# A change to a kernel

A Trainium2 kernel in raw Bass. Each change is traced through the code before it is run; then its result is given, and at the end why.

## The inputs

From the reference program:

~~~python
D_MODEL = 1024
BATCH = 1
SEQ = 256
DEPTH = 2
HEAD_DIM = 64
ROPE_THETA = 10000.0
Q_BLOCK = 128
LN_EPS = 1e-5
A_HEADS = 4
A_KV_RANK = 128
A_IDX_HEADS = 4
A_IDX_DIM = 64
A_TOPK_MAX = 256
B_HEADS = 4
B_BLOCK = 256
B_TOPK_BLOCKS = 3
C_HEADS = 8
C_KV_HEADS = 2
C_WINDOW = 128
N_BRANCH = 3
A_W = A_HEADS * HEAD_DIM
B_W = B_HEADS * HEAD_DIM
C_W = C_HEADS * HEAD_DIM
MIX_W = A_W + B_W + C_W
IN_SIZES = (A_W, A_KV_RANK, A_IDX_HEADS * A_IDX_DIM, A_IDX_DIM, A_IDX_HEADS,
            B_W, B_W, B_W,
            C_W, C_KV_HEADS * HEAD_DIM, C_KV_HEADS * HEAD_DIM,
            N_BRANCH * D_MODEL)
N_IN = sum(IN_SIZES)
N_EXPERTS = 16
N_GROUPS = 4
EXPERTS_PER_GROUP = N_EXPERTS // N_GROUPS
TOP_K = 2
D_EXPERT = 512
DN_ALPHA = (2 * DEPTH) ** 0.25
DN_BETA = (8 * DEPTH) ** -0.25
CHUNK = 64
N_BRANCHES = 3
BRANCH_WIDTH = 512
SB_HEADS = 8
SB_HEAD_DIM = BRANCH_WIDTH // SB_HEADS
CONV_CHANNELS = BRANCH_WIDTH
CONV_WIDTH = 31
GLA_HEADS = 4
GLA_GATE_RANK = 16
def setup_inputs(seed=0):
    out = dict(first_inputs(seed))
    for name, value in second_inputs(seed + 1).items():
        if name != "x":
            out[name + "_2"] = value
    return out
def setup_inputs(seed=0):
    import zlib
    import numpy as np
    out = dict(_drawn_inputs(seed))
    spreads = {}
    factors = {'c_sinks': 4.986, 'conv_ln_b_2': 4.765, 'gla_b_alpha_2': 8.0}
    for name, (base, spread) in spreads.items():
        noise = np.random.default_rng([zlib.crc32(name.encode()), seed]).standard_normal(out[name].shape)
        drawn = base * np.exp(spread * noise) if base else spread * noise
        out[name] = __import__('jax').numpy.asarray(drawn.astype(out[name].dtype))
    for name, factor in factors.items():
        out[name] = (out[name] * factor).astype(out[name].dtype)
    return out
~~~

## The kernel

This version passes the check below. Parts that the changes do not touch are left out, as marked.

~~~python
from contextlib import ExitStack
import concourse.bass as bass
from concourse import mybir
F32 = mybir.dt.float32
F32R = mybir.dt.float32r
I32 = mybir.dt.int32
ALU = mybir.AluOpType
ACT = mybir.ActivationFunctionType
AX = mybir.AxisListType
P = 128
DM = 1024
TT = 2
DEPTH = 2
DH = 64
# ... lines 15 to 27 left out
N_GATE = 3 * DM
# ... lines 29 to 35 left out
S_Q, S_K, S_V, CONV, L_Q, L_K, L_V, L_R, L_LR, GATE2 = 0, 512, 1024, 1536, 2560, 2816, 3072, 3584, 4096, 4112
# ... lines 37 to 56 left out
    def value(self, scale=1, more=0):
        v = self.const * scale + more
        for reg, step in self.terms:
            v = reg * (step * scale) + v
        return v
# ... lines 62 to 64 left out
    def slot(self, n):
        return self.const % n
def plan_mixer1():
    t, s, steps = 4 + 2, 0, []
    def step(kind, n_t=0, n_s=0, **more):
        nonlocal t, s
        steps.append(dict(kind=kind, t=t, s=s, **more))
        t, s = t + n_t, s + n_s
    def gate(n, half):
        step("gate", n=n, half=half)
    groups = [(1, 0), (1, 1), (2, 0), (2, 1), (3, 0), (3, 1), (0, 0), (0, 1)]
    def scores(i):
# ... lines 77 to 90 left out
    for i, (grp, tt) in enumerate(groups):
        here = dict(grp=grp, tt=tt, n=i)
        last = i == len(groups) - 1
# ... lines 94 to 109 left out
    for i, st in enumerate(steps):
# ... lines 111 to 121 left out
def plan_mixer2():
# ... lines 123 to 126 left out
    def step(kind, n_t=0, n_g=0, n_s=0, **more):
        nonlocal t, g, s
        steps.append(dict(kind=kind, t=t, g=g, s=s, **more))
        t, g, s = t + n_t, g + n_g, s + n_s
    def unit():
        k, (what, i, half) = next(units)
        if half == 0:
            fills[what, i] = g
        step("unit", n_g=2 * (half == 0), k=k, what=what, i=i, half=half, fill=fills[what, i])
    def hi():
        nonlocal n_hi
        step("hi", k=n_hi)
        n_hi += 1
    def lo():
        nonlocal n_lo
        step("lo", k=n_lo)
        n_lo += 1
    def take(n):
        nonlocal done
        step("taps", taps=(done, done + n))
        done += n
    def out(what, i):
        step(what + "_out", i=i, fill=fills[what, i])
    def group(kind, i):
        step(kind, n_t={"probs_t": 1 + groups[i][1], "values": 1}.get(kind, 0), n_s=(kind == "scores"),
             grp=groups[i][0], tt=groups[i][1], n=i)
    def plain(taps=0):
        unit()
        hi()
        lo()
        if taps:
            take(taps)
    plain()
    plain()
    out("proj", 1)
    step("conv_u")
    plain()
    step("taps_t", n_t=1)
    plain()
    step("conv_t", n_t=2)
    out("proj", 2)
    plain(3)
    plain(3)
    out("proj", 3)
    plain(3)
# ... lines 172 to 214 stand in the diff
    hi()
# ... lines 216 to 228 stand in the diff
    hi()
    step("gla_out", n_t=2)
    unit()
# ... lines 232 to 243 stand in the diff
    assert next(units, None) is None and done == TAPS and t == 36 and g == 30 and s == S_MIX2
    return steps, t
PLAN2, T_AFTER_MIX2 = plan_mixer2()
def shape_constants():
    import numpy as np
    i = np.arange(P)
# ... lines 250 to 252 left out
    earlier = np.where(k < q, 0.0, NEG)
    zero = np.zeros((P, P))
    inv = (np.float32(1.0) / (np.float32(10000.0) ** (np.arange(0, DH, 2, dtype=np.float32) / np.float32(DH)))).astype(np.float32)
    ang = np.arange(TT * P, dtype=np.float32)[:, None] * inv[None, :]
    cos, sin = np.cos(ang).astype(np.float32), np.sin(ang).astype(np.float32)
    rope = np.concatenate([cos, cos, -sin, sin], axis=1).reshape(TT, P, 4 * DH // 2)
    parts = {
# ... lines 260 to 270 left out
        "chunk_of": (q // 64 == np.arange(2)[None, :]) * 1.0,
    }
    at, n = {}, 0
    for name, a in parts.items():
        at[name] = (n, n + a.shape[1])
        n += a.shape[1]
    return np.concatenate([np.asarray(a, np.float32) for a in parts.values()], axis=1), at
def build(nc, d, const_at, stacks=2):
    d_const, out = d["shape_constants"], d["out_0_dram"]
    n_const = d_const.shape[1]
    with ExitStack() as ctx:
        def sb(name, shape, dt=F32, scope=ctx):
            return scope.enter_context(nc.sbuf_tensor(name, shape, dt))
        def sem(name):
            return ctx.enter_context(nc.semaphore(name))
        g_bank = [ctx.enter_context(nc.psum_tensor(f"g_bank{i}", [P, 512], F32)) for i in range(4)]
        t_bank = [ctx.enter_context(nc.psum_tensor(f"t_bank{i}", [P, 512], F32)) for i in range(2)]
# ... lines 288 to 295 left out
        gains = sb("gains", [P, 2, DM])
# ... lines 297 to 309 left out
        def c(name, a=0, b=None):
            lo, hi = const_at[name]
            return const[:, lo + a:(hi if b is None else lo + b)]
# ... lines 313 to 315 left out
        gate = sb("gate", [P, TT, N_GATE], scope=mix1)
# ... lines 317 to 326 left out
        probs_t = rot[:, :, DM:DM + 512].rearrange("p k (h q) -> p k h q", h=4)
# ... lines 328 to 374 left out
        proj = sb("proj", [P, TT, N_PROJ2], scope=mix2)
        gate2 = sb("gate2", [P, TT, N_GATE], scope=mix2)
        qk_t = sb("qk_t", [P, 8, TT * P], scope=mix2)
        logit = sb("logit", [P, 4, 256], scope=mix2)
        soft = sb("soft", [P, 4, 256], scope=mix2)
        probs_t2 = sb("probs_t2", [P, 2, 4, P], scope=mix2)
        conv_in = sb("conv_in", [P, 4, TAPS - 1 + TT * P], scope=mix2)
        conv_y = sb("conv_y", [P, 4, TT * P], scope=mix2)
        taps = sb("taps", [P, 4, 32], scope=mix2)
        lam = sb("lam", [P, 8], scope=mix2)
        mean_sq8 = sb("mean_sq8", [P, TT, 4], scope=mix2)
        mix_y = gate2[:, :, 0:DM]
        mix_junk = proj[:, 1, 3 * DM:4 * DM]
        gla_gain = proj[:, 0, CONV + 512:CONV + 1024]
        b_alpha = proj[:, 1, CONV + 512:CONV + 768]
        w_alpha = proj[0:16, 1, CONV + 768:CONV + 1024]
# ... lines 391 to 397 stand in the diff
        soft_heads = soft[:, :, :].rearrange("p (t a) n -> p t a n", t=2)
# ... lines 399 to 406 stand in the diff
        conv_tmp = gate2[:, 0, N_GATE - 2 * TT * P:N_GATE].rearrange("p (a n) -> p a n", a=2)
        ATTN2 = (0, 1536, 2048)
        mix2.close()
        const_in, x_in, small_in, gains_in, router_in, x_out = (
            sem(n) for n in ("const_in", "x_in", "small_in", "gains_in", "router_in", "x_out"))
        landed = [sem(f"landed{i}") for i in range(2 * RING)]
        fences = {e: sem(f"fence_{i}") for i, e in enumerate(
            (nc.sync.engine, nc.scalar.engine, nc.vector.engine, nc.tensor.engine, nc.gpsimd.engine))}
        credits = sem("credits")
        hi_ready, lo_ready, w_used = sem("hi_ready"), sem("lo_ready"), sem("w_used")
        g_free = [sem(f"g_free{i}") for i in range(4)]
        t_ready, s_ready, s_free = sem("t_ready"), sem("s_ready"), sem("s_free")
        t_free = [sem(f"t_free{i}") for i in range(2)]
        xt_hi_ready, xt_ready, x_ready = sem("xt_hi_ready"), sem("xt_ready"), sem("x_ready")
        qkv_ready, lat_t_ready, kv_lat_ready, rot_ready, rot_t_ready = (
            sem(n) for n in ("qkv_ready", "lat_t_ready", "kv_lat_ready", "rot_ready", "rot_t_ready"))
        kv_lat_done, returned = sem("kv_lat_done"), sem("returned")
        relu_ready, chosen_ready, max_ready, probs_ready, probs_t_ready, attn_ready = (
            sem(n) for n in ("relu_ready", "chosen_ready", "max_ready", "probs_ready", "probs_t_ready", "attn_ready"))
        gate_ready, merged_ready, var_ready, rstd_ready, out_ready, row_out = (
            sem(n) for n in ("gate_ready", "merged_ready", "var_ready", "rstd_ready", "out_ready", "row_out"))
        router_split, aff_ready, in_grp_ready, rounds_ready, onehot_ready, onehot_t_ready, comb_slot_ready = (
            sem(n) for n in ("router_split", "aff_ready", "in_grp_ready", "rounds_ready", "onehot_ready",
                             "onehot_t_ready", "comb_slot_ready"))
        xg_hi_ready, xg_ready, silu_ready, hid_ready, hid_hi_ready, hid_t_ready, y_hi_ready, y_ready = (
            sem(n) for n in ("xg_hi_ready", "xg_ready", "silu_ready", "hid_ready", "hid_hi_ready", "hid_t_ready",
                             "y_hi_ready", "y_ready"))
        (square_ready, normed_ready, up_silu_ready, ffn_hid_ready, ffn_hi_ready, ffn_t_ready, proj_ready, conv_u_ready,
         conv_in_ready, taps_ready, qk_t_ready, logit_ready, soft_ready, log_w_ready, stick_ready, probs_t2_ready,
         branch_ready, conv_y_ready, conv_mid_ready, lr_t_ready, alpha_in_ready, alpha_soft_ready, log_alpha_ready,
         gla_q_ready, decay_ready, k_dec_ready, state_ready, merged2_ready, gate2_ready, pad_ready, mixer_in, alpha_in) = (
            sem(n) for n in (
                "square_ready", "normed_ready", "up_silu_ready", "ffn_hid_ready", "ffn_hi_ready", "ffn_t_ready",
                "proj_ready", "conv_u_ready", "conv_in_ready", "taps_ready", "qk_t_ready", "logit_ready", "soft_ready",
# ... lines 441 to 447 stand in the diff
            return (2 * u.const + h) % (2 * RING)
        def half_of(ring, u, h):
            hs = half_slot(u, h)
            return ring[:, hs // 2, (hs % 2) * HALF:(hs % 2 + 1) * HALF]
        def unit_is_used(eng, u):
            eng.wait_ge(w_used, u.value(2, 2 * RING + 2))
        def half_is_split(u, h):
            nc.tensor.wait_ge(lo_ready, u.value(2, 2 * RING + 1 + h))
        def split_hi(u, h):
# ... lines 457 to 459 left out
            nc.scalar.activation(half_of(w_hi, u, h), half_of(w_raw, u, h), ACT.Copy).then_inc(hi_ready, 1)
# ... lines 461 to 469 left out
        def mm3(dst, a_hi, a_lo, b_hi, b_lo, first, last):
            nc.tensor.matmul(dst, a_hi, b_hi, start=first, stop=False)
            nc.tensor.matmul(dst, a_hi, b_lo, start=False, stop=False)
            return nc.tensor.matmul(dst, a_lo, b_hi, start=False, stop=last)
# ... lines 474 to 476 left out
        def t_wait(t):
            nc.tensor.wait_ge(t_free[t.slot(2)], t.turn(2).value(1, 1))
            return t_bank[t.slot(2)]
# ... lines 480 to 504 left out
        def act_xt(t, quads, batches=None):
            for i, (tt, kq) in enumerate(batches or xt_batches(range(TT), range(quads))):
                nc.scalar.wait_ge(t_ready, (t + i).value(1, 1))
                nc.scalar.activation(xt_hi[:, 4 * kq:4 * kq + 4, tt * P:(tt + 1) * P],
                                     t_bank[(t + i).slot(2)][:, :].rearrange("p (a b) -> p a b", a=4),
                                     ACT.Copy).then_inc(xt_hi_ready, 1)
        def dve_xt(t, n, quads, batches=None, each=False):
            for i, (tt, kq) in enumerate(batches or xt_batches(range(TT), range(quads))):
                nc.vector.wait_ge(xt_hi_ready, (n + i).value(1, 1))
                nc.vector.tensor_tensor(xt_lo[:, 4 * kq:4 * kq + 4, tt * P:(tt + 1) * P],
                                        t_bank[(t + i).slot(2)][:, :].rearrange("p (a b) -> p a b", a=4),
                                        xt_hi[:, 4 * kq:4 * kq + 4, tt * P:(tt + 1) * P].bitcast(F32),
                                        ALU.subtract).then_inc(t_free[(t + i).slot(2)], 1)
# ... lines 518 to 527 left out
        def layer_norm(src, dst, norm, gain, bias, gains_at, times=1):
# ... lines 529 to 538 left out
            for tt in range(TT):
# ... lines 540 to 544 left out
                dve.tensor_tensor(dst[:, tt, :], dst[:, tt, :], bias, ALU.add).then_inc(row_ready, 1)
# ... lines 546 to 570 left out
        def fence(eng):
            eng.sem_inc(fences[eng.engine], 1)
# ... lines 573 to 613 left out
        def _(sp):
            sp.dma_start(const[:, :], d_const).then_inc(const_in, 16)
            sp.dma_start(x[:, :, :], d["x"].rearrange("a (t p) n -> p (a t) n", p=P)).then_inc(x_in, 16)
            def load(u, src, n=512, k=4):
                s = u.slot(RING)
                dst = w_raw[:, s, :].rearrange("p (k n) -> p k n", k=k)[:, :, 0:n]
                for h in range(2):
# ... lines 621 to 624 left out
                    sp.dma_start(dst[:, a:a + k // 2, :], src[:, a:a + k // 2, :]).then_inc(landed[hs], 16)
                    sp.sem_inc(landed[hs], 16)
# ... lines 627 to 667 left out
            if stacks == 2:
# ... lines 669 to 707 left out
                for h in range(AHEAD):
                    sp.wait_ge(lo_ready, end.value(2, 1 + h))
                    sp.sem_inc(landed[half_slot(end, h)], 32)
# ... lines 711 to 718 left out
        def _(pool):
            pool.dma_start(w_router[:, :, :], d["router_w"].rearrange("(k p) n -> p k n", p=P)).then_inc(router_in, 16)
            pool.dma_start(b_router[:, :], d["router_b"].rearrange("(a n) -> a n", a=1).to_broadcast([P, NE])).then_inc(router_in, 16)
# ... lines 722 to 777 left out
        def _(act):
# ... lines 779 to 785 left out
            def experts(at_r, rnd):
                def run(part, g):
                    count = plus(At(0, (rnd, 16)), 0, g, 4)
                    for what, e, half, place in walk(part, at_r, g):
# ... lines 790 to 817 left out
                        else:
                            act.wait_ge(s_ready, plus(at_r["s"], 0, g, 1).value(1, 1))
                            act.activation(y_hi[:, bass.ds(g, 1), :], s_bank[:, :].unsqueeze(1), ACT.Copy).then_inc(y_hi_ready, 1)
# ... lines 821 to 823 left out
            with act.Fori(0, DEPTH) as l:
# ... lines 825 to 828 left out
                for blk in range(5):
# ... lines 830 to 833 left out
                    for tt in range(TT):
                        b = (f + (2 * blk + tt)).slot(4)
                        act.activation(qkv[:, tt, blk * 512:blk * 512 + n], g_bank[b][:, 0:n], ACT.Copy).then_inc(g_free[b], 1)
                    act.drain().then_inc(qkv_ready, 1)
                    if blk == 0:
                        for tt in range(TT):
                            act.wait_ge(t_ready, (t + (4 + tt)).value(1, 1))
                            act.activation(lat_t[:, tt, :], t_bank[tt][:, 0:P], ACT.Copy).then_inc(t_free[tt], 1)
# ... lines 842 to 845 left out
                    if blk == 4:
                        act.wait_ge(kv_lat_done, l + 1)
                        for tt in range(TT):
                            b = (f + (10 + tt)).slot(4)
                            act.activation(kv_lat[:, tt, :], g_bank[b][:, 0:P], ACT.Copy).then_inc(g_free[b], 1)
                        act.drain().then_inc(kv_lat_ready, 1)
                for st in PLAN1:
                    kind = st["kind"]
                    if kind == "rt":
                        tf = t + st["t"]
                        act.wait_ge(t_ready, tf.value(1, 1))
                        act.activation(rot_t[:, 2 * st["j"]:2 * st["j"] + 2, :],
                                       t_bank[tf.slot(2)][:, :].rearrange("p (a b) -> p a b", a=2), ACT.Copy).then_inc(t_free[tf.slot(2)], 1)
                        if st["j"] == 7:
                            act.drain().then_inc(rot_t_ready, 1)
                    elif kind == "gate":
# ... lines 862 to 864 left out
                        if half:
                            unit_is_used(act, u + k)
                            for tt in range(TT):
                                b = (f + (12 + 2 * n + tt)).slot(4)
                                act.activation(gate[:, tt, n * 512:(n + 1) * 512], g_bank[b][:, :], ACT.Tanh, scale=0.5).then_inc(g_free[b], 1)
# ... lines 870 to 889 left out
                    elif kind == "probs_t":
                        for kt in range(1 + st["tt"]):
                            tf = t + (st["t"] + kt)
                            act.wait_ge(t_ready, tf.value(1, 1))
                            act.activation(probs_t[:, kt, :, :], t_bank[tf.slot(2)][:, :].rearrange("p (h q) -> p h q", h=4),
                                           ACT.Copy).then_inc(t_free[tf.slot(2)], 1)
# ... lines 896 to 905 left out
                act.activation(router_t[:, :], s_bank[0:NE, 0:TT * P], ACT.Copy).then_inc(s_free, 1)
# ... lines 907 to 909 left out
                act.activation(aff[:, :, :], t_bank[tf.slot(2)][:, 0:TT * NE].rearrange("p (a b) -> p a b", a=TT),
                               ACT.Sigmoid).then_inc(t_free[tf.slot(2)], 1)
# ... lines 912 to 922 left out
            for l in range(DEPTH):
                first, mixer, second = layer2(l, done)
                def in_root(i, n, junk):
# ... lines 926 to 929 left out
                    act.sem_inc(square_ready, 1)
# ... lines 931 to 935 left out
                def hand_over(i, n, u_last, fills, junk, factor, t_next, split):
                    act.activation(root_of[:, :], c("ones", 0, 1), ACT.Sqrt)
                    for tt in range(TT):
# ... lines 939 to 944 left out
                        for nb in range(2):
                            act.activation(junk[:, nb * 512:(nb + 1) * 512], g_bank[fills[tt][nb].slot(4)][:, :], ACT.Square,
                                           scale=DM ** -0.5 / factor, accum_out=mean_sq[:, tt, nb:nb + 1])
# ... lines 948 to 955 left out
                def feed_forward(at, i, n, w, t_next):
# ... lines 957 to 966 left out
                    def hid_t(tj, b=0):
                        for tt in range(TT):
                            tf = tj + tt
                            act.wait_ge(t_ready, tf.value(1, 1))
                            act.activation(ffn_t_hi[:, b, :, tt * P:(tt + 1) * P], t_bank[tf.slot(2)][:, 0:256].rearrange("p (a b) -> p a b", a=2),
                                           ACT.Copy).then_inc(ffn_hi_ready, 1)
# ... lines 973 to 999 left out
                def proj_out(i, fill):
                    blk = PROJ2_ORDER[i]
                    unit_is_used(act, u + UNITS2.index(("proj", i, 1)))
                    for tt in range(TT):
                        b = (f + (fill + tt)).slot(4)
                        act.activation(proj[:, tt, blk * 512:(blk + 1) * 512], g_bank[b][:, :],
                                       {4: ACT.Sigmoid, 7: ACT.Silu}.get(blk, ACT.Copy),
                                       scale=rstd_in[:, tt:tt + 1]).then_inc(g_free[b], 1)
# ... lines 1008 to 1017 left out
                for st in PLAN2:
# ... lines 1019 to 1023 left out
                    elif kind == "lr_out":
                        unit_is_used(act, u + UNITS2.index(("lr", 0, 0)))
                        b = (f + st["fill"]).slot(4)
                        act.activation(lr_t[:, :], g_bank[b][0:16, 0:TT * P], ACT.Copy).then_inc(g_free[b], 1)
                        act.drain().then_inc(lr_t_ready, 1)
                        act.sem_inc(g_free[(f + (st["fill"] + 1)).slot(4)], 1)
                    elif kind == "taps_t":
                        tf = t + st["t"]
                        act.wait_ge(t_ready, tf.value(1, 1))
                        act.activation(taps[:, :, :], t_bank[tf.slot(2)][:, 0:P].rearrange("p (c t) -> p c t", c=4),
                                       ACT.Copy).then_inc(t_free[tf.slot(2)], 1)
                        act.drain().then_inc(taps_ready, 1)
                    elif kind == "conv_t":
                        act.wait_ge(pad_ready, l + 1)
                        for tt in range(TT):
                            tf = t + (st["t"] + tt)
                            act.wait_ge(t_ready, tf.value(1, 1))
                            act.activation(conv_in[:, :, TAPS - 1 + tt * P:TAPS - 1 + (tt + 1) * P],
                                           t_bank[tf.slot(2)][:, :].rearrange("p (c n) -> p c n", c=4), ACT.Copy).then_inc(t_free[tf.slot(2)], 1)
                        act.drain().then_inc(conv_in_ready, 1)
                    elif kind == "qk":
                        for j in range(4):
                            tf = t + (st["t"] + j)
                            act.wait_ge(t_ready, tf.value(1, 1))
                            act.activation(qk_t[:, 2 * j:2 * j + 2, :], t_bank[tf.slot(2)][:, :].rearrange("p (a b) -> p a b", a=2),
                                           ACT.Copy).then_inc(t_free[tf.slot(2)], 1)
                        act.drain().then_inc(qk_t_ready, 1)
                        act.preload_act_table_set("natural_log_exp_and_others")
                    elif kind == "gate_out":
# ... lines 1053 to 1055 left out
                        unit_is_used(act, u + UNITS2.index(("gate", n, 1)))
                        for tt in range(TT):
                            b = (f + (st["fill"] + tt)).slot(4)
                            act.activation(gate2[:, tt, n * 512:(n + 1) * 512], g_bank[b][:, :], ACT.Tanh,
                                           scale=rstd_half[:, tt:tt + 1]).then_inc(g_free[b], 1)
                        act.drain().then_inc(gate2_ready, 1)
                    elif kind == "soft":
# ... lines 1063 to 1066 left out
                    elif kind == "stick":
# ... lines 1068 to 1071 left out
                    elif kind == "probs_t":
                        for kt in range(1 + st["tt"]):
                            tf = t + (st["t"] + kt)
                            act.wait_ge(t_ready, tf.value(1, 1))
                            act.activation(probs_t2[:, kt, :, :], t_bank[tf.slot(2)][:, :].rearrange("p (h q) -> p h q", h=4),
                                           ACT.Copy).then_inc(t_free[tf.slot(2)], 1)
# ... lines 1078 to 1080 left out
                    elif kind == "conv_norm":
                        act_root(At(4 + 5, (l, 11)))
                        act.wait_ge(conv_mid_ready, l + 1)
                        act.activation(proj[:, :, ATTN2[1]:ATTN2[1] + 512], proj[:, :, ATTN2[1]:ATTN2[1] + 512], ACT.Silu)
                        act.drain().then_inc(conv_ready, 1)
                    elif kind == "alpha":
                        act.preload_act_table_set("natural_log_exp_and_others")
                        act.wait_ge(alpha_in_ready, l + 1)
                        soft_tail(log_alpha.rearrange(flat), log_tmp)
                        act.drain().then_inc(alpha_soft_ready, 1)
# ... lines 1091 to 1099 stand in the diff
                        act.activation(decay.rearrange(flat), t_bank[tf.slot(2)][:, :], ACT.Exp).then_inc(t_free[tf.slot(2)], 1)
                        tf = t + (st["t"] + 1)
# ... lines 1102 to 1108 stand in the diff
                act_xt(t + T_AFTER_MIX2, 2, LATE_BRANCHES)
                for k in range(6):
                    ahead(u + 29, k)
                    if k == 4:
                        act_xt(t + (T_AFTER_MIX2 + 4), 2, MERGED[0])
                ahead(u + 35)
# ... lines 1115 to 1120 left out
        def _(pe):
            pe.sem_inc(w_used, 2 * RING)
            pe.sem_inc(credits, 1)
# ... lines 1124 to 1334 left out
            for l in range(DEPTH):
# ... lines 1336 to 1359 left out
                def feed_forward(at, i, w, n_xt):
                    u, f, t, s0 = at["u"], at["g"], at["t"], at["s"]
                    q0 = At(w * FB, (l, 2 * FB))
                    def gate_up(uj, sj, halves=(0, 1)):
# ... lines 1364 to 1377 left out
                        if halves[-1] == 1:
                            pe.sem_inc(s_ready, 1)
# ... lines 1380 to 1424 left out
                for st in PLAN2:
# ... lines 1426 to 1508 left out
                    elif kind == "gla_q":
                        pe.wait_ge(proj_ready, 8 * l + 6)
                        bank = t_wait(t + st["t"])
                        for a in range(4):
                            h2, tt = a // 2, a % 2
                            last = pe.transpose(bank[:, a * P:(a + 1) * P], proj[:, tt, L_Q + h2 * P:L_Q + (h2 + 1) * P], ident)
                        last.then_inc(t_ready, 1)
                    elif kind == "decay":
# ... lines 1517 to 1522 left out
                        for h2 in range(2):
                            for tt in range(TT):
                                a = h2 * 4 + tt * 2
                                last = pe.matmul(bank[:, a:a + 2], log_alpha[:, tt, h2 * P:(h2 + 1) * P], c("chunk_of"), start=True, stop=True)
                        last.then_inc(t_ready, 1)
                    elif kind == "states":
                        pe.wait_ge(k_dec_ready, l + 1)
                        pe.wait_ge(proj_ready, 8 * l + 7)
                        tt = st["half"]
# ... lines 1532 to 1539 stand in the diff
                        for tt in range(TT):
                            bank = t_wait(t + (st["t"] + tt))
                            pe.wait_ge(state_ready, 4 * l + (2 * tt + 2))
# ... lines 1543 to 1550 stand in the diff
                for i, (tt, j) in enumerate(LATE_BRANCHES):
                    br = BRANCH2_ORDER[1 + j]
                    bank = t_wait(t + (T_AFTER_MIX2 + i))
                    for j in range(4):
                        last = pe.transpose(bank[:, j * P:(j + 1) * P], proj[:, tt, ATTN2[br] + j * P:ATTN2[br] + (j + 1) * P], ident)
                    last.then_inc(t_ready, 1)
                def merged_quads(blk):
# ... lines 1558 to 1563 left out
                for blk in range(2):
                    for j, br in enumerate(BRANCH2_ORDER):
# ... lines 1566 to 1606 left out
        def _(dve):
            dve.sem_inc(lo_ready, 2 * RING)
            for b in g_free + t_free:
                dve.sem_inc(b, 1)
            dve.sem_inc(s_free, 1)
            dve.sem_inc(x_ready, 1)
            dve.sem_inc(row_ready, TT)
            dve.sem_inc(hid_ready, 2)
            dve.sem_inc(ffn_hid_ready, 1)
            dve.sem_inc(normed_ready, 1)
            dve.sem_inc(credits, 2)
# ... lines 1618 to 1624 left out
            def rope(src, lo, heads):
                dst = rot[:, :, lo:lo + heads * DH].rearrange("p t (h d) -> p t h d", d=DH)
# ... lines 1627 to 1653 left out
            with dve.Fori(0, DEPTH) as l:
# ... lines 1655 to 1681 left out
                for st in PLAN1_VECTOR:
# ... lines 1683 to 1685 left out
                    elif kind == "index":
# ... lines 1687 to 1691 left out
                        dve.sem_inc(s_free, 1)
# ... lines 1693 to 1702 left out
                        for tt in st["tiles"]:
# ... lines 1704 to 1740 left out
                    elif kind == "values":
# ... lines 1742 to 1755 left out
                        dve.drain().then_inc(t_free[tf.slot(2)], 1)
                        dve.sem_inc(attn_ready, 1)
# ... lines 1758 to 1806 left out
                dve.tensor_copy(n_grp[:, :], t_bank[tf.slot(2)][:, 2 * NG:3 * NG]).then_inc(t_free[tf.slot(2)], 1)
# ... lines 1808 to 1844 left out
                with dve.Fori(0, R) as r:
                    at_r = in_round(l, done + r)
                    rnd = done + r
                    def run(part, g):
                        count = plus(At(0, (rnd, 16)), 0, g, 4)
                        for what, e, half, place in walk(part, at_r, g):
# ... lines 1851 to 1860 left out
                            elif what == "gather":
                                first_count = plus(At(0, (rnd, 8)), 1 if part == "start" else 3, g, 2)
                                for i in range(2):
                                    tf = place + i
                                    dve.wait_ge(xg_hi_ready, (first_count + i).value())
                                    dve.tensor_tensor(xg_lo[:, 4 * i:4 * i + 4, :], t_bank[tf.slot(2)][:, :].rearrange("p (a b) -> p a b", a=4),
                                                      xg_hi[:, 4 * i:4 * i + 4, :].bitcast(F32), ALU.subtract).then_inc(t_free[tf.slot(2)], 1)
# ... lines 1868 to 1871 left out
                            elif what == "hid_t":
                                dve.wait_ge(hid_hi_ready, count.value(1, e + 1))
                                dve.tensor_tensor(hid_t_lo[:, e % 2, :, :], t_bank[place.slot(2)][:, :].rearrange("p (a b) -> p a b", a=4),
                                                  hid_t_hi[:, e % 2, :, :].bitcast(F32), ALU.subtract).then_inc(t_free[place.slot(2)], 1)
# ... lines 1876 to 1896 left out
            for l in range(DEPTH):
                first, mixer, second = layer2(l, done)
                def norm_in(dst, layer, i, tt):
                    dve.wait_ge(pre_in, 48 * layer + (16 * i + 16))
                    dve.drain()
                    for kq in range(2):
                        cols = slice(kq * 512, (kq + 1) * 512)
                        dve.tensor_tensor(dst[:, tt, cols], x[:, tt, cols], gains[:, 0, cols], ALU.mult).then_inc(normed_ready, 1)
# ... lines 1905 to 1911 left out
                def hand_over(i, n, sq, u_last, dst, fills, factor, times, nxt, split):
                    dve.wait_ge(post_in, 48 * l + (16 * i + 16))
                    for tt in range(TT):
                        def scaled(nb):
                            cols = slice(nb * 512, (nb + 1) * 512)
                            b = fills[tt][nb].slot(4)
                            dve.tensor_tensor(dst[:, tt, cols], g_bank[b][:, :], gains[:, 1, cols], ALU.mult).then_inc(g_free[b], 1)
# ... lines 1919 to 1944 left out
                def feed_forward(at, n, sq, i, w, nxt):
# ... lines 1946 to 1952 left out
                    def hidden(q, banks=s_tiles):
# ... lines 1954 to 1958 left out
                        if banks is s_tiles:
                            dve.sem_inc(s_free, 1)
                    def hid_t(tj, q, b=0):
                        for tt in range(TT):
# ... lines 1963 to 1965 left out
                            dve.tensor_tensor(ffn_t_lo[:, b, :, part], t_bank[tf.slot(2)][:, 0:256].rearrange("p (a b) -> p a b", a=2),
                                              ffn_t_hi[:, b, :, part].bitcast(F32), ALU.subtract).then_inc(t_free[tf.slot(2)], 1)
# ... lines 1968 to 1971 left out
                    for fill in range(4):
                        dve.sem_inc(g_free[(f + fill).slot(4)], 1)
# ... lines 1974 to 2010 left out
                for st in PLAN2:
# ... lines 2012 to 2022 left out
                    elif kind == "scores":
# ... lines 2024 to 2032 left out
                        dve.sem_inc(logit_ready, 1)
# ... lines 2034 to 2052 left out
                    elif kind == "values":
# ... lines 2054 to 2059 left out
                        dve.drain().then_inc(t_free[tf.slot(2)], 1)
                        dve.sem_inc(branch_ready, 1)
                    elif kind == "conv_back":
                        dve.drain()
                        for tt in range(TT):
                            tf = t + (st["t"] + tt)
                            dve.wait_ge(t_ready, tf.value(1, 1))
                            dve.bn_stats(stats[:, tt, 0:6], t_bank[tf.slot(2)][:, :])
# ... lines 2068 to 2074 left out
                        for tt in range(TT):
                            tf = t + (st["t"] + tt)
                            dve.scalar_tensor_tensor(out=proj[:, tt, ATTN2[1]:ATTN2[1] + 512], in0=t_bank[tf.slot(2)][:, :], scalar=mean_var[:, tt, 0:1],
                                                     in1=conv_row[:, 0:512], op0=ALU.subtract, op1=ALU.mult).then_inc(t_free[tf.slot(2)], 1)
                    elif kind == "conv_norm":
                        dve.wait_ge(rstd_ready, At(4 + 5, (l, 11)).value(1, 1))
                        dve.drain()
                        for tt in range(TT):
                            part = proj[:, tt, ATTN2[1]:ATTN2[1] + 512]
# ... lines 2084 to 2086 left out
                    elif kind == "alpha":
                        dve.wait_ge(alpha_in, 48 * l + 48)
                        for tt in range(TT):
                            tf = t + (st["t"] + tt)
                            dve.wait_ge(t_ready, tf.value(1, 1))
                            dve.scalar_tensor_tensor(out=log_alpha[:, tt, :], in0=t_bank[tf.slot(2)][:, 0:256], scalar=rstd_in[:, tt:tt + 1], in1=b_alpha,
                                                     op0=ALU.mult, op1=ALU.add).then_inc(t_free[tf.slot(2)], 1)
                        dve.drain().then_inc(alpha_in_ready, 1)
                    elif kind == "alpha_end":
                        dve.wait_ge(alpha_soft_ready, l + 1)
                        la = log_alpha.rearrange(flat)
                        dve.scalar_tensor_tensor(out=la, in0=la, scalar=0.0, in1=log_tmp, op0=ALU.min, op1=ALU.subtract)
                        dve.drain()
                        dve.tensor_scalar(la, la, 1.0 / 16.0, None, ALU.mult)
                        dve.drain().then_inc(log_alpha_ready, 1)
# ... lines 2102 to 2135 stand in the diff
                        dve.reciprocal(mean_sq8[:, :, :], mean_sq8[:, :, :]).then_inc(var_ready, 1)
                        dve.wait_ge(rstd_ready, At(4 + 4, (l, 11)).value(1, 1))
                        dve.wait_ge(proj_ready, 8 * l + 8)
                        for tt in range(TT):
                            dve.tensor_tensor(gla_o[:, tt, :].rearrange("p (h n) -> p h n", h=4), gla_o[:, tt, :].rearrange("p (h n) -> p h n", h=4),
                                              mean_sq8[:, tt, :].unsqueeze(2).to_broadcast([P, 4, P]), ALU.mult)
                        dve.drain()
                        for tt in range(TT):
                            dve.tensor_tensor(gla_o[:, tt, :], gla_o[:, tt, :], gla_gain, ALU.mult)
                        dve.drain()
                        for tt in range(TT):
                            dve.tensor_tensor(proj[:, tt, ATTN2[2]:ATTN2[2] + 512], gla_o[:, tt, :], proj[:, tt, L_R:L_R + 512], ALU.mult)
# ... lines 2148 to 2150 left out
                for pad in (30, 31):
                    dve.sem_inc(g_free[(f + pad).slot(4)], 1)
                for blk in range(2):
                    for j, br in enumerate(BRANCH2_ORDER):
# ... lines 2155 to 2158 left out
                        for tt in range(TT):
# ... lines 2160 to 2162 left out
                            tmp = gla_o[:, tt, :]
# ... lines 2164 to 2194 left out
~~~

## The check

Each version is built for the chip and then run in the instruction-level simulator with its race detector on. The run must end, and the outputs must be finite and agree with the reference within bounds. A version can fail by a data race, a semaphore race, a deadlock, NaN or inf, wrong values, a read of memory that it has not written, or a refusal by the build. The simulator fills memory that was never written with NaN and refuses most reads of bytes that still belong to an earlier tile.

## Change 1, to the kernel above

~~~diff
--- before.py
+++ after.py
@@ -172,43 +172,25 @@
     step("qk", n_t=4)
     plain(3)
     out("proj", 4)
-    group("scores", 0)
-    group("soft", 0)
-    take(1)
-    unit()
-    hi()
-    group("scan", 0)
-    group("stick", 0)
-    lo()
-    unit()
-    hi()
-    lo()
-    group("probs_t", 0)
-    for i, what in enumerate((("proj", 5), ("proj", 6), None), 1):
+    for i, (what, taps) in enumerate(((("lr", 0), 1), (("proj", 5), 1), (("proj", 6), 1), (("gate", 0), 1))):
         group("scores", i)
         group("soft", i)
-        take(1)
+        take(taps)
         unit()
         hi()
         group("scan", i)
         group("stick", i)
-        group("values", i - 1)
-        if i == 1:
-            out("lr", 0)
-        if what:
-            out(*what)
+        if i:
+            group("values", i - 1)
+        out(*what)
         lo()
-        unit()
-        hi()
-        lo()
+        if i == 0:
+            plain(1)
+        plain()
         group("probs_t", i)
-    out("gate", 0)
-    unit()
-    hi()
-    lo()
-    take(2)
+    plain(2)
+    out("proj", 7)
     group("values", 3)
-    out("proj", 7)
     step("alpha", n_t=2)
     unit()
     step("alpha_end")
@@ -216,13 +198,13 @@
     lo()
     take(1)
     step("gla_q", n_t=1)
-    plain()
+    plain(1)
     out("gate", 1)
     step("decay", n_t=2)
     step("k_dec")
     plain(2)
     step("states", n_t=2, half=0)
-    plain(2)
+    plain(3)
     out("gate", 2)
     step("states", n_t=2, half=1)
     plain(2)
@@ -232,12 +214,11 @@
     lo()
     take(3)
     out("gate", 3)
-    plain(3)
+    plain()
     step("conv_back", n_t=2)
     plain()
     step("conv_norm")
     out("gate", 4)
-    plain()
     step("branches_t", n_t=2)
     plain()
     out("gate", 5)
@@ -391,7 +372,7 @@
         conv_row = gains[:, 1, :]
         flat = "p a b -> p (a b)"
         taps_raw = probs_t2[0:32, 0, :, :].rearrange(flat)
-        state = qk_t[:, :, :].rearrange("p (c h) n -> p c h n", c=4)
+        state = qk_t[:, :, 0:P].rearrange("p (c h) n -> p c h n", c=4)
         k_dec = logit[:, :, :].rearrange("p (t c) n -> p t c n", t=TT)
         logits = (logit[:, :, :].rearrange("p (t a) n -> p t a n", t=2),
                   proj[:, :, CONV:CONV + 512].rearrange("p t (a n) -> p t a n", a=2))
@@ -399,8 +380,8 @@
         log_alpha = soft[:, 0:2, :]
         decay = soft[:, 2:4, :]
         log_tmp = logit[:, 0:2, :].rearrange(flat)
-        kv_new = probs_t2[:, 1, :, :].rearrange(flat)
-        lin_qt = gains[:, 0, 0:512].rearrange("p (h n) -> p h n", h=2)
+        gla_sq = soft[:, :, :].rearrange("p (t a) n -> p t (a n)", t=TT)
+        lin_qt = gains[:, 0, :].rearrange("p (v h n) -> p v h n", v=2, h=2)
         lr_t = sb("lr_t", [16, TT * P], scope=mix2)
         gla_o = logit[:, :, :].rearrange("p (t a) n -> p t (a n)", t=TT)
         merged2 = proj[:, :, 512:512 + DM]
@@ -441,7 +422,7 @@
                 "log_w_ready", "stick_ready", "probs_t2_ready", "branch_ready", "conv_y_ready", "conv_mid_ready",
                 "lr_t_ready", "alpha_in_ready", "alpha_soft_ready", "log_alpha_ready", "gla_q_ready", "decay_ready",
                 "k_dec_ready", "state_ready", "merged2_ready", "gate2_ready", "pad_ready", "mixer_in", "alpha_in"))
-        conv_ready = sem("conv_ready")
+        conv_ready, decay_k_ready, gla_sq_ready = sem("conv_ready"), sem("decay_k_ready"), sem("gla_sq_ready")
         pre_in, post_in, gla_ready, row_ready = sem("pre_in"), sem("post_in"), sem("gla_ready"), sem("row_ready")
         router_t_ready, comb_ready = sem("router_t_ready"), sem("comb_ready")
         def half_slot(u, h):
@@ -1091,9 +1072,11 @@
                     elif kind == "gla_q":
                         tf = t + st["t"]
                         act.wait_ge(t_ready, tf.value(1, 1))
-                        act.activation(lin_qt[:, :, :], t_bank[tf.slot(2)][:, :].rearrange("p (h n) -> p h n", h=2), ACT.Copy,
-                                       scale=DH ** -0.5).then_inc(t_free[tf.slot(2)], 1)
-                        act.drain().then_inc(gla_q_ready, 1)
+                        for v in range(2):
+                            act.activation(lin_qt[:, v, :, :], t_bank[tf.slot(2)][:, :].rearrange("p (h n) -> p h n", h=2), ACT.Copy,
+                                           scale=c("chunk_of", v, v + 1))
+                        act.drain().then_inc(t_free[tf.slot(2)], 1)
+                        act.sem_inc(gla_q_ready, 1)
                     elif kind == "decay":
                         tf = t + st["t"]
                         act.wait_ge(t_ready, tf.value(1, 1))
@@ -1102,7 +1085,19 @@
                         act.wait_ge(t_ready, tf.value(1, 1))
                         act.activation(lam[:, :], t_bank[tf.slot(2)][:, 0:8], ACT.Exp).then_inc(t_free[tf.slot(2)], 1)
                         act.drain().then_inc(decay_ready, 1)
+                    elif kind == "k_dec":
+                        act.wait_ge(decay_k_ready, l + 1)
+                        for tt in range(TT):
+                            for c2 in range(2):
+                                act.activation(k_dec[:, tt, c2, :], decay[:, tt, :], ACT.Copy, scale=c("chunk_of", c2, c2 + 1))
+                        act.drain().then_inc(k_dec_ready, 1)
                     elif kind == "gla_out":
+                        for tt in range(TT):
+                            tf = t + (st["t"] + tt)
+                            act.wait_ge(t_ready, tf.value(1, 1))
+                            act.activation(gla_sq[:, tt, :], t_bank[tf.slot(2)][:, :], ACT.Square)
+                            act.activation(gla_o[:, tt, :], t_bank[tf.slot(2)][:, :], ACT.Copy).then_inc(t_free[tf.slot(2)], 1)
+                            act.drain().then_inc(gla_sq_ready, 1)
                         act.activation(root_of[:, :], c("ones", 0, 1), ACT.Sqrt)
                         act.wait_ge(var_ready, At(4 + 4, (l, 11)).value(1, 1))
                         act.activation(mean_sq8[:, :, :], mean_sq8[:, :, :], ACT.Sqrt).then_inc(rstd_ready, 1)
@@ -1532,8 +1527,10 @@
                         for c2 in range(2):
                             bank = t_wait(t + (st["t"] + c2))
                             for h2 in range(2):
-                                last = pe.matmul(bank[:, h2 * 256:(h2 + 1) * 256], k_dec[:, tt, c2, h2 * P:(h2 + 1) * P],
-                                                 proj[:, tt, L_V + h2 * 256:L_V + (h2 + 1) * 256], start=True, stop=True)
+                                for v in range(2):
+                                    last = pe.matmul(bank[64 * v:64 * v + 64, h2 * P:(h2 + 1) * P],
+                                                     k_dec[:, tt, c2, h2 * P + 64 * v:h2 * P + 64 * v + 64],
+                                                     proj[:, tt, L_V + (2 * h2 + v) * P:L_V + (2 * h2 + v + 1) * P], start=True, stop=True)
                             last.then_inc(t_ready, 1)
                     elif kind == "gla_out":
                         pe.wait_ge(gla_q_ready, l + 1)
@@ -1543,8 +1540,9 @@
                             for c2 in range(2):
                                 for h2 in range(2):
                                     a = tt * P + c2 * 64
-                                    last = pe.matmul(bank[64 * c2:64 * c2 + 64, h2 * 256:(h2 + 1) * 256], lin_qt[:, h2, a:a + 64],
-                                                     state[:, 2 * tt + c2, h2, :], start=True, stop=True)
+                                    for v in range(2):
+                                        last = pe.matmul(bank[64 * c2:64 * c2 + 64, (2 * h2 + v) * P:(2 * h2 + v + 1) * P],
+                                                         lin_qt[:, v, h2, a:a + 64], state[:, 2 * tt + c2, h2, :], start=True, stop=True)
                             last.then_inc(t_ready, 1)
                 pe.wait_ge(gla_ready, l + 1)
                 pe.wait_ge(conv_ready, l + 1)
@@ -2102,34 +2100,24 @@
                     elif kind == "k_dec":
                         dve.wait_ge(decay_ready, l + 1)
                         dve.wait_ge(proj_ready, 8 * l + 6)
-                        dve.tensor_tensor(decay, decay, proj[:, :, L_K:L_K + 256], ALU.mult)
-                        dve.drain()
-                        for tt in range(TT):
-                            for c2 in range(2):
-                                dve.tensor_scalar(k_dec[:, tt, c2, :], decay[:, tt, :], c("chunk_of", c2, c2 + 1), None, ALU.mult)
-                        dve.drain().then_inc(k_dec_ready, 1)
+                        dve.scalar_tensor_tensor(out=decay, in0=decay, scalar=DH ** -0.5, in1=proj[:, :, L_K:L_K + 256], op0=ALU.mult, op1=ALU.mult)
+                        dve.drain().then_inc(decay_k_ready, 1)
                     elif kind == "states":
-                        block_mask = c("chunk_of").unsqueeze(1).unsqueeze(3).to_broadcast([P, 2, 2, P])
                         for ch in range(2 * st["half"], 2 * st["half"] + 2):
                             tf = t + (st["t"] + ch % 2)
-                            dst = state[:, 0, :, :].rearrange("p h (v n) -> p h v n", v=2) if ch == 0 else kv_new.rearrange("p (h v n) -> p h v n", h=2, v=2)
+                            kv = t_bank[tf.slot(2)][:, 0:256].rearrange("p (h n) -> p h n", h=2)
                             dve.wait_ge(t_ready, tf.value(1, 1))
-                            dve.tensor_tensor(dst, t_bank[tf.slot(2)][:, :].rearrange("p (h v n) -> p h v n", h=2, v=2), block_mask, ALU.mult)\
-                               .then_inc(t_free[tf.slot(2)], 1)
-                            dve.drain()
+                            if ch == 0:
+                                dve.tensor_copy(state[:, 0, :, :], kv)
                             for h2 in range(2) if ch else ():
                                 dve.scalar_tensor_tensor(out=state[:, ch, h2, :], in0=state[:, ch - 1, h2, :], scalar=lam[:, h2 * 4 + ch:h2 * 4 + ch + 1],
-                                                         in1=kv_new[:, h2 * 256:(h2 + 1) * 256], op0=ALU.mult, op1=ALU.add)
-                            dve.drain().then_inc(state_ready, 1)
+                                                         in1=kv[:, h2, :], op0=ALU.mult, op1=ALU.add)
+                            dve.drain().then_inc(t_free[tf.slot(2)], 1)
+                            dve.sem_inc(state_ready, 1)
                     elif kind == "gla_out":
                         for tt in range(TT):
-                            tf = t + (st["t"] + tt)
-                            dve.wait_ge(t_ready, tf.value(1, 1))
-                            dve.tensor_copy(gla_o[:, tt, :], t_bank[tf.slot(2)][:, :]).then_inc(t_free[tf.slot(2)], 1)
-                            dve.drain()
-                            dve.tensor_tensor(kv_new, gla_o[:, tt, :], gla_o[:, tt, :], ALU.mult)
-                            dve.drain()
-                            dve.tensor_reduce(mean_sq8[:, tt, :], kv_new.rearrange("p (h n) -> p h n", h=4), AX.X, ALU.add)
+                            dve.wait_ge(gla_sq_ready, TT * l + (tt + 1))
+                            dve.tensor_reduce(mean_sq8[:, tt, :], gla_sq[:, tt, :].rearrange("p (h n) -> p h n", h=4), AX.X, ALU.add)
                         dve.drain()
                         dve.tensor_scalar(mean_sq8[:, :, :], mean_sq8[:, :, :], 1.0 / 128.0, RMS_EPS, ALU.mult, ALU.add)
                         dve.drain()
~~~

### Trace

1. Hunks in order:
- Plan: group loop rebuilt (four trips, `lr` out in trip 0, `gate 0` out in trip 3), `proj 7` out moved before `values 3`, taps moved, one late `plain` removed.
- Aliases: `state` is `qk_t[:, :, 0:P]`; `kv_new` is gone; `gla_sq` covers all of `soft`; `lin_qt` covers all 1024 columns of `gains[:, 0]`.
- Semaphores `decay_k_ready` and `gla_sq_ready` are new.
- Scalar: `gla_q` writes two masked copies; `k_dec` masking and the `gla_out` evacuation and square arrive.
- Tensor: states in 64-partition blocks; `gla_out` per head.
- Vector: `k_dec`, `states` and `gla_out` shrink.

2. Do the plan's totals still meet `done == TAPS and t == 36 and g == 30 and s == S_MIX2`? Old taps in the changed region: 1+3+2+1+2+2+2+3+3 = 19. New: 4 in the loop, 1 in `plain(1)`, then 2, 1, 1, 2, 3, 2, 3 = 19. No `n_t` changes and four groups remain, so t and s hold. Units after `out("proj", 4)`: old 2+6+1+1+1+1+1+1+1+1+1+1+1 = 19; new 4+1+4 = 9, then `plain(2)`, the `alpha` unit, and eight more, which is 19. The iterator is exhausted as before.

3. Is each `out` after both halves of its unit? `UNITS2` is left out, but the old order and `u + 29` fit 16 proj halves, one `lr` and 12 gate halves. Two plains precede `out("proj", 1)`, so index 2 is the first unit of the plan. Index 10 is then trip 0's first unit. The old code put 10, 11 and 12 before the outs of `lr` and `proj 5`, consistent with `lr` = 10. New trips: 0 takes 10, 11, 12 and outs `lr`; 1 takes 13, outs proj 5 (11,12), takes 14; 2 takes 15, outs proj 6 (13,14), takes 16; 3 takes 17, outs gate 0 (15,16), takes 18. `plain(2)` takes 19, and proj 7 (17,18) goes out. Then 20 and 21 precede gate 1 (19,20); 22 and 23 precede gate 2 (21,22); 24 and 25 precede gate 3; 26 and 27 precede gate 4; 28 precedes gate 5 (27,28). Each is complete, with the `lr` position an inferred fact.

4. Can the four-bank g ring deadlock? A fill pair reuses the banks of the pair two earlier. Index 13 needs `lr` out (trip 0); 15 needs proj 5 out (trip 1); 17 needs proj 6 out (trip 2); 19 needs gate 0 out (trip 3); 21 needs proj 7 out; 23 needs gate 1 out; 25 needs gate 2 out; 27 needs gate 3 out. All those outs stand earlier in the plan. Each `unit` still has one `hi` and one `lo`.

5. Do taps finish before `conv_back`? 12 before the groups plus 19, the last being `take(3)` before `out("gate", 3)`. Done is 31 when `conv_back` comes.

6. `gla_q`: bank columns are (h2, tt, 128), and `lin_qt[:, v, h2, 0:256]` takes them. 2·2·256 = 1024, exactly the row. The scale `c("chunk_of", v, v + 1)` is [128,1], one on partitions 64v..64v+63, so the other head is zeroed. Copy with a pointer scale is also the form in `proj_out`. The bank is freed on the drain after both reads. Does anything else live in `gains[:, 0, 512:1024]`? The mixer aliases printed name only `gains[:, 1, :]` as `conv_row`. The pre-gain reader is `norm_in` on Vector, long past. The next load's wait is left out, but its row already included columns 0:512, used until the same `gla_out` matmuls.

7. `k_dec`: Vector multiplies decay by `DH ** -0.5` and K, drains, increments `decay_k_ready`; Scalar waits l+1, writes four [128,256] masks into `logit`, drains and increments `k_dec_ready` once. Scalar's `decay` step has already given `decay_ready`, so no cycle arises. Is `log_tmp` in `logit` still being read? Its reader is `alpha_end` on Vector, which precedes the `decay_k_ready` drain. The DH factor left Q and entered K once; the state is linear in K, so the value stands.

8. `states`: output `bank[64v:64v+64, h2*128:...]`, lhsT of 64 columns for head 2h2+v, rhs V of that head, N=128. Start partitions 0 and 64 are legal column tiles. Every write has `start=True` and nothing accumulates, so cleared written-bits cost nothing; the Trainium skill states that only bits are cleared, never data. The 256 columns read are covered on all 128 partitions by the four matmuls. Chunk 0 copies; chunk 1 reads `state[:, 0]` after the drain, `lam[:, h2*4+1]`, and one PSUM input, which is legal. Chunk 3 reads `state[:, 2]` likewise. `t_free` now rises on the drain, after both h2 reads. `state_ready` follows that drain and gains four per layer, matching `4 * l + (2 * tt + 2)`.

9. `gla_out` on Tensor: with masked Q, head 2h2+v lands at columns (2h2+v)·128. Chunk rows 64·c2 receive `state[:, 2 * tt + c2, h2]`. For tt=1, c2=1: a=192, state 3. Correct.

10. `gla_out` on Scalar: `gla_sq[:, 0]` overwrites `log_alpha`, `gla_sq[:, 1]` overwrites `decay`. Tensor read `log_alpha` in `decay`, whose t_ready Scalar waited for; `decay` was read by Scalar itself. `gla_o` overwrites `k_dec`; Tensor read it in `states`, before the `gla_out` matmuls whose t_ready is awaited. No live bytes are lost.

11. Square and Copy both read the bank, but `t_free` hangs on Copy alone. Could Tensor overwrite the bank under Square? The Trainium skill gives ScalarE a strict FIFO, and the Copy streams the same bank after Square, so Copy's completion follows Square's reads. A pedantic detector is the residual doubt.

12. Vector waits `TT * l + (tt + 1)`: 1, 2, then 3, 4; Scalar increments on drains, twice per layer. `mean_sq8` goes back through `var_ready`; Vector reads `gla_o` only after `rstd_ready`, later on Scalar than both drains. The removed Vector t_ready waits guarded only bank reads that moved away. `mean_sq8` takes sums of squares over 128 and still multiplies by 1/128.

13. Weighing: counts, ring order, head indexing, scale and aliases all hold. The riskiest new access is Scalar's square into `soft` and copy into `logit`, closed by `act.wait_ge(t_ready, tf.value(1, 1))` on the `gla_out` tile. Next is the bank release on Copy. The forecast is that the version passes.

Verdict before the run: it passes the check (chance of passing: 82 in 100).

### Result

The version passed the check. It also gave the right result on a Trainium2 chip.

## Why change 1 passed

A near version failed with a data race:

~~~text
PsumBankConflict: PSUM bank conflict (core 0): PE WRITE(t_bank0) and the earlier PE WRITE(t_bank0) both use PSUM bank 4, partitions 0-31, and nothing orders them: the earlier instruction is PE instruction #6219 and engine PE is only synchronized with PE instructions through #6190. PSUM collision: two Tensor Engine matmuls from different row tiles (stationary operands at SBUF partitions 0 and 64, tiling mode 64x64) write the same PSUM bank quadrant (partitions 0-63 and 0-63) without ordering. The PE array runs different row tiles of one tiling mode concurrently; on trn2 this is NRT error 1004 (PSUM_COLLISION) at 4 or more fp32 columns per matmul and silently wrong sums at 1-2 columns.
[cut]
~~~

From that version to this one (the hunks that bear on the fault; one other is left out):

~~~diff
--- before.py
+++ after.py
@@ -382,5 +382,5 @@
         log_tmp = logit[:, 0:2, :].rearrange(flat)
         gla_sq = soft[:, :, :].rearrange("p (t a) n -> p t (a n)", t=TT)
-        lin_qt = gains[:, 0, 0:512].rearrange("p (h n) -> p h n", h=2)
+        lin_qt = gains[:, 0, :].rearrange("p (v h n) -> p v h n", v=2, h=2)
         lr_t = sb("lr_t", [16, TT * P], scope=mix2)
         gla_o = logit[:, :, :].rearrange("p (t a) n -> p t (a n)", t=TT)
@@ -1073,7 +1073,9 @@
                         tf = t + st["t"]
                         act.wait_ge(t_ready, tf.value(1, 1))
-                        act.activation(lin_qt[:, :, :], t_bank[tf.slot(2)][:, :].rearrange("p (h n) -> p h n", h=2), ACT.Copy,
-                                       scale=DH ** -0.5).then_inc(t_free[tf.slot(2)], 1)
-                        act.drain().then_inc(gla_q_ready, 1)
+                        for v in range(2):
+                            act.activation(lin_qt[:, v, :, :], t_bank[tf.slot(2)][:, :].rearrange("p (h n) -> p h n", h=2), ACT.Copy,
+                                           scale=c("chunk_of", v, v + 1))
+                        act.drain().then_inc(t_free[tf.slot(2)], 1)
+                        act.sem_inc(gla_q_ready, 1)
                     elif kind == "decay":
                         tf = t + st["t"]
@@ -1541,6 +1543,5 @@
                                     for v in range(2):
                                         last = pe.matmul(bank[64 * c2:64 * c2 + 64, (2 * h2 + v) * P:(2 * h2 + v + 1) * P],
-                                                         lin_qt[64 * v:64 * v + 64, h2, a:a + 64],
-                                                         state[64 * v:64 * v + 64, 2 * tt + c2, h2, :], start=True, stop=True)
+                                                         lin_qt[:, v, h2, a:a + 64], state[:, 2 * tt + c2, h2, :], start=True, stop=True)
                             last.then_inc(t_ready, 1)
                 pe.wait_ge(gla_ready, l + 1)
~~~

It could most easily have broken in the `gla_out` matmuls. For one `c2`, both heads `v` write the same partitions `64 * c2:64 * c2 + 64` of one bank, at different columns.

The line that keeps this right is `lin_qt[:, v, h2, a:a + 64], state[:, 2 * tt + c2, h2, :]`. Both operands span all 128 partitions, so `v = 0` and `v = 1` are not different row tiles. The head is selected by zeros instead: `lin_qt` holds two copies of Q, each scaled by `c("chunk_of", v, v + 1)`.

The near version sliced `lin_qt[64 * v:64 * v + 64, ...]` and the matching `state` rows. Its message names stationary operands at SBUF partitions 0 and 64, tiling mode 64x64, both writing partitions 0-63 of PSUM bank 4 (`t_bank0`) with nothing ordering them. The message prints no source line, but those operands fit only this matmul among the printed ones, likely at `c2 = 0`.

The deciding rule is in the message and in the PSUM skill page alike: different row tiles of one tiling mode may not write one bank and quadrant at once; here the columns are disjoint. With 128 columns per matmul, the message's case is error 1004.

In `states` the contraction covers all 128 partitions and `v` picks the output partitions, so only column tiles differ.

The trace in hindsight. Steps 8 and 9 decided the values: each head lands at columns `(2h2+v)·128`, and the masked Q removes the other head. The recount agrees: 19 taps and 19 units on both sides, 12 + 19 = 31 taps.

The row-tile question was never asked. Step 8 checked only column tiles in `states`, and step 9 stopped at indexing, so the full-partition operands that prevent the near version's collision went uncredited. Step 13 put the greatest risk in the `soft` and `logit` overwrites instead.

Step 3's `lr` index was inferred from the old order and `u + 29`, because `UNITS2` is left out, and step 6 left the wait of the next `gains` load open; the passing run settles both for this build. Step 11's doubt about freeing the bank on Copy raised no complaint in the simulator.

To carry over. When a matmul is split per head, check whether the split slices the contraction partitions: two matmuls of one tiling mode with stationary operands at different start partitions must not write the same PSUM bank and quadrant unordered, even at disjoint columns. Zero-masked operands over all 128 partitions avoid this.
